# A change to a kernel

A Trainium2 kernel in raw Bass. Each change is traced through the code before it is run; then its result is given, and at the end why.

## The inputs

From the reference program:

~~~python
D_MODEL = 1024
BATCH = 1
SEQ = 512
DEPTH = 1
GRID_W = 64
POOL_WINDOWS = (2, 4, 8, 16)
POOL_WIDTH = D_MODEL // 2
POOL_GROUP = POOL_WIDTH // len(POOL_WINDOWS)
ATTN_HEADS = 8
HEAD_DIM = (D_MODEL // 2) // ATTN_HEADS
ATTN_WIDTH = ATTN_HEADS * HEAD_DIM
MIX_WIDTH = POOL_WIDTH + ATTN_WIDTH
WIN_ROWS_MAX = 8
WIN_COLS = 16
N_EXPERTS = 16
EC_CAPACITY = 2
D_EXPERT = 2 * D_MODEL
PLE_DIM = 256
RMS_EPS = 1e-6
DEPTH_2 = 2
N_A_LAYERS = DEPTH_2 // 2
N_B_LAYERS = DEPTH_2 - N_A_LAYERS
EPS = 1e-6
CHUNK = 128
A_WIDTH = 2 * D_MODEL
A_GROUP_WIDTH = 256
A_GROUPS = A_WIDTH // A_GROUP_WIDTH
HEAD_DIM_2 = 128
DILATED_GROUPS = ((128, 1), (512, 4), (2048, 16))
N_GROUPS = len(DILATED_GROUPS)
Q_HEADS_PER_GROUP = D_MODEL // HEAD_DIM_2
KV_HEADS_PER_GROUP = 2
Q_PER_KV = Q_HEADS_PER_GROUP // KV_HEADS_PER_GROUP
N_Q_HEADS = N_GROUPS * Q_HEADS_PER_GROUP
N_KV_HEADS = N_GROUPS * KV_HEADS_PER_GROUP
B_WIDTH = Q_HEADS_PER_GROUP * HEAD_DIM_2
BAND = 128
def setup_inputs(seed=0):
    out = dict(first_inputs(seed))
    for name, value in second_inputs(seed + 1).items():
        if name != "x":
            out[name + "_2"] = value
    return out
def setup_inputs(seed=0):
    import zlib
    import numpy as np
    out = dict(_drawn_inputs(seed))
    spreads = {}
    factors = {'norm_mix': 4.053,
     'pool_scale': 4.054,
     'q_norm': 8.0,
     'k_norm': 8.0,
     'rpb': 5.334,
     'norm_ffn': 4.328,
     'norm_ple': 8.0,
     'norm_ple_post': 6.953,
     'a_ada_b_2': 8.0,
     'a_norm_g_2': 6.822,
     'a_sgu_g_2': 8.0,
     'a_b_spatial_2': 8.0,
     'kv_ada_b_2': 8.0,
     'kv_norm_g_2': 8.0,
     'k_norm_g_2': 8.0,
     'b_ada_b_2': 8.0,
     'b_norm_g_2': 8.0,
     'b_q_norm_g_2': 8.0}
    for name, (base, spread) in spreads.items():
        noise = np.random.default_rng([zlib.crc32(name.encode()), seed]).standard_normal(out[name].shape)
        drawn = base * np.exp(spread * noise) if base else spread * noise
        out[name] = __import__('jax').numpy.asarray(drawn.astype(out[name].dtype))
    for name, factor in factors.items():
        out[name] = (out[name] * factor).astype(out[name].dtype)
    return out
~~~

## The kernel

This version passes the check below. Parts that the changes do not touch are left out, as marked.

~~~python
from contextlib import ExitStack
import numpy as np
import concourse.bass as bass
from concourse import mybir
P = 128
D = 1024
KD = D // P
S = 512
NT = S // P
HD1, H1 = 64, 8
ROWS, COLS = 8, 64
WIN = 16
NE, CAP, F = 16, 64, 2048
H2, NG, KV2 = 8, 3, 2
EPS = 1e-6
NEG = -1e30
# ... lines 17 to 22 stand in the diff
AX = mybir.AxisListType
COL_ROWS = (("norm_mix", KD), ("norm_ple", KD), ("a_norm_g_2", KD), ("kv_norm_g_2", KD),
            ("b_norm_g_2", KD), ("pool_scale", 4), ("a_sgu_g_2", 16), ("a_ada_b_2", 16),
            ("kv_ada_b_2", 16), ("b_ada_b_2", 16), ("q_norm", 1), ("k_norm", 1),
            ("b_q_norm_g_2", 1), ("k_norm_g_2", 1), ("c_2", KD))
# ... lines 28 to 33 left out
def grid_constants():
    i = np.arange(P)
    ident = np.eye(P, dtype=np.float32)
    blocks = (i[:, None] // HD1 == i[None, :] // HD1).astype(np.float32)
    jmod = np.broadcast_to((i % CAP + 1).astype(np.float32), (P, P))
# ... lines 39 to 57 left out
    for w in (2, 4, 8, 16):
        lo = np.clip(t - w // 2, 0, S - 1)
        hi = np.clip(t + (w - w // 2) - 1, 0, S - 1)
        cnt.append(1.0 / (hi - lo + 1))
    return early, late, wins, np.stack(cnt).astype(np.float32)
def bass_kernel(nc, a, out):
# ... lines 64 to 69 left out
    with ExitStack() as ctx:
        base = (nc.sbuf_base + 31) // 32 * 32
        def at(name, kb, shape, dt=F32):
            return nc.alloc_sbuf_tensor_at(name, shape, dt, offset=base + int(kb * 1024))
        X = at("x_res", 0, [P, NT, D])
        RAW = [at(f"raw{i}", 16 + 8 * i, [P, SLAB]) for i in range(RING)]
        WHI = [at(f"w_hi{i}", 48 + 8 * i, [P, SLAB], F32R) for i in range(2)]
        WLO = [at(f"w_lo{i}", 64 + 8 * i, [P, SLAB], F32R) for i in range(2)]
        AH = at("act_hi", 80, [P, KD, S], F32R)
# ... lines 79 to 88 stand in the diff
        UP = at("u_padded", 152, [P, 4, S + 16])
        Q1 = at("q1", 160.5, [P, 4, S])
        K1 = at("k1", 168.5, [P, 4, S])
# ... lines 92 to 94 left out
        ACC1 = at("ada_acc1", 136, [P, D])
# ... lines 96 to 100 left out
        WP = at("w_pool_sb", 98, [P, 4, P])
        CNT = at("cnt_row", 100, [P, 512])
        S1 = [at(f"s1_{i}", 102 + 1.5 * i, [P, 384]) for i in range(2)]
# ... lines 104 to 120 stand in the diff
        PL = at("p_lo", 176, [P, 2, S], F32R)
        PTOK = at("p_tok", 180, [P, NT, 256])
        WORK = [at(f"topk_work{i}", 184 + 2 * i, [NE, S]) for i in range(2)]
        MASK = at("topk_mask", 188, [NE, S])
        RANK = at("topk_rank", 190, [NE, S])
        WR = at("w_router_sb", 192, [P, KD, NE])
        AFF = at("affinity", 192.5, [P, NT, NE + 1])
        POS = at("position", 193, [P, NT, NE + 1])
        VV = at("v_rows", 152, [P, NT, 2 * D])
# ... lines 130 to 148 left out
        CE = at("const_early", 201, [P, 3 * P + CAP])
# ... lines 150 to 154 left out
        ident, blocks64, jmod = CE[:, 0:P], CE[:, P:2 * P], CE[:, 2 * P:3 * P]
        stack64 = CE[:, 3 * P:3 * P + CAP]
# ... lines 157 to 183 left out
        def ada_done(i):
            return 11 * (i // 4) + 3 * (i % 4) + 2 if i >= 0 else 0
        stream, n_of, before = [], {"W": [], "A": []}, {}
        def slab(kind, src):
            stream.append((src, kind, len(n_of[kind])))
            n_of[kind].append(len(stream) - 1)
            return len(n_of[kind]) - 1
# ... lines 191 to 207 left out
        for i in range(6):
            W_IN.append(slab("W", fm_src(w_in, 256 * i)))
            ada_slabs(1 if 1 <= i <= 4 else 0)
        W_V = tm_slabs(w_in, 0, 1, 1536)
        W_OUT = tm_slabs(a["w_out"][0], 0, 1)
# ... lines 213 to 221 stand in the diff
            W_AV.append([])
            for i in range(2):
                W_AV[h].append(slab("W", tm_src(w_a, 4 * i, 2048 + 512 * h)))
# ... lines 225 to 236 left out
        W_VK = [slab("W", fm_src(a["w_kv_2"], 768 + 256 * g)) for g in range(NG)]
# ... lines 238 to 292 left out
        COUNT_BEFORE_E = dict(count)
# ... lines 294 to 352 left out
        def bank(key):
            i, _, _, r0 = fills[key]
            return PS[(i - r0) % 8]
        def fill_no(key):
            return fills[key][0] + 1
        PS = [ctx.enter_context(nc.psum_tensor(f"bank{i}", [P, 512], F32)) for i in range(8)]
        def sem(name):
            return ctx.enter_context(nc.semaphore(name))
# ... lines 361 to 366 stand in the diff
        s_const, s_rows, s_x = sem("consts_loaded"), sem("rows_loaded"), sem("x_loaded")
        s_wins, s_ga, s_wp, s_cnt = sem("windows_loaded"), sem("gate_a_bias"), sem("w_pool_loaded"), sem("counts_loaded")
        s_rpb, s_pad, s_bias = sem("rpb_loaded"), sem("rpb_zeroed"), sem("bias_loaded")
        s_init, s_cols, s_csil, s_cexp = sem("dve_init"), sem("cols_ready"), sem("c_silu"), sem("c_exp")
        n_sq, n_ms, n_sqrt, n_rstd, n_xn = (sem(x) for x in ("norm_sq", "norm_ms", "norm_sqrt", "norm_rstd", "norm_x"))
        f_hi, f_lo = sem("split_hi"), sem("split_lo")
        h_sq, h_rec = sem("head_sq"), sem("head_rec")
# ... lines 374 to 386 stand in the diff
        def tm_used(ws, key):
            halves[0] += 1
            used_by[ws[0]] = (half_used, halves[0])
            used_by[ws[1]] = (filled, fill_no(key))
        for i, w in enumerate(W_IN):
            used_by[w] = (filled, fill_no(("in", 2 * i + 1)))
        tm_used(W_V[0], ("v", 3))
# ... lines 394 to 401 stand in the diff
            tm_used(W_AV[h], ("av", h, 3))
        for g in range(8):
            used_by[W_AU[g]] = (filled, fill_no(("au", g, 1)))
            used_by[W_AZ[g]] = (filled, fill_no(("az", g, 1)))
# ... lines 406 to 408 left out
        for g in range(NG):
            used_by[W_K[g]] = (filled, fill_no(("k2", 2 * g + 1)))
            used_by[W_VK[g]] = (filled, fill_no(("v2", g, 3)))
        for g in range(NG):
            for i in range(4):
                used_by[W_Q[g][i]] = (filled, fill_no(("q2", g, 2 * i + 1)))
        for i in range(4):
            used_by[W_Z[i]] = (filled, fill_no(("z", 2 * i + 1)))
        for h in range(2):
# ... lines 418 to 423 stand in the diff
            if g == 0:
                return ap[:, t * P:(t + 1) * P]
            return ap.rearrange("p (i r) -> p r i", r=NT)[:, t, :]
# ... lines 427 to 441 left out
            return t, h, kts, len(kts) * P
        slopes = [2.0 ** (-8.0 * (i + 1) / (NG * H2)) for i in range(NG * H2)]
# ... lines 444 to 454 stand in the diff
                       lambda x: to_order(x, g))
        def q2_final(dve, head_final, g, j):
# ... lines 457 to 460 left out
        def _(sp):
            sp.dma_start(CE[:, :], c_early).then_inc(s_const, 16)
            for name, rows in COL_ROWS:
                src = a[name]
# ... lines 465 to 469 left out
            def load(n):
                src, _, _ = stream[n]
                if n >= RING:
                    _, kind, i = stream[n - RING]
                    if kind == "W":
                        sp.wait_ge(lo_ready, i + 1)
                    else:
                        sp.wait_ge(ada_step, ada_done(i))
                sp.dma_start(raw3(n, src.shape[1]), src).then_inc(loaded[slot(n)], 16)
            for n in range(N_E - 1):
                load(n)
                if n == 1:
                    sp.dma_start(CW[:, :], c_wins).then_inc(s_wins, 16)
                    sp.dma_start(GATE_A[:, :], bc(a["a_ada_b_2"], 2 * D, D)).then_inc(s_ga, 16)
            sp.wait_ge(filled, fill_no(("pool", 3)))
            sp.dma_start(GROW[:, :], bc(a["norm_ffn"], 0, D)).then_inc(s_grow, 16)
            sp.dma_start(CL[:, :], c_late).then_inc(s_late, 16)
# ... lines 487 to 511 stand in the diff
                    g = W_AU.index(i)
                    if g >= 2:
                        sp.wait_ge(freed["dve"], fills[("am", g - 2, 1)][2])
                    sp.dma_start(BS[g % 2][:, :], bc(a["a_b_spatial_2"], g * P, P)).then_inc(s_bs[g % 2], 16)
                load(n)
            sp.wait_ge(x_upd, 32)
            sp.dma_start(out[0].rearrange("(t p) d -> p t d", p=P), X[:, :, :]).then_inc(s_store, 16)
            sp.wait_ge(s_store, 16)
        @block.gpsimd
        def _(pool):
# ... lines 522 to 559 left out
            for g in range(4):
# ... lines 561 to 564 left out
                lo, hi, reach = 0, S + 16, 1
                for k in range(g + 1):
# ... lines 567 to 573 left out
                    else:
                        lo, hi = lo + reach, hi - reach
                        nc.gpsimd.tensor_tensor(nxt[:, lo:hi], cur[:, lo - reach:hi - reach],
                                                cur[:, lo + reach:hi + reach], ALU.add).then_inc(p_step, 1)
# ... lines 578 to 582 left out
                nc.gpsimd.tensor_tensor(DT[:, g, :], cur[:, 8:8 + S], CNT[:, :], ALU.mult).then_inc(p_step, 1)
                n += 1
                pool.wait_ge(p_step, n)
# ... lines 586 to 592 stand in the diff
        @block.tensor
        def _(pe):
            mm = nc.tensor.matmul
            at_fill = [0]
            def begin(key):
                assert order[at_fill[0]] == key, (order[at_fill[0]], key)
                at_fill[0] += 1
                i, _, _, r0 = fills[key]
                if i - r0 >= 8:
                    _, eng, n, _ = fills[order[i - 8]]
                    pe.wait_ge(freed[eng], n)
                return bank(key)
            def norm(k):
# ... lines 606 to 612 stand in the diff
                            if t == 0:
                                banks.append(begin(("norm", k, kc)))
                            last = nc.tensor.transpose(banks[kc][:, t * P:(t + 1) * P],
                                                       XNORM[k][:, t, kc * P:(kc + 1) * P], ident)
                            if t == NT - 1:
                                last.then_inc(filled, 1)
            def slab_ready(w):
                pe.wait_ge(lo_ready, w + 1)
                return WHI[w % 2], WLO[w % 2]
            def fm_chunk(w, c, key, ah, al, f0=None):
                hi, lo = slab_ready(w)
# ... lines 624 to 632 left out
            def tm_unit(ws, keys, ah, al, f0=None):
                banks = []
                for s in range(2):
                    hi, lo = slab_ready(ws[s])
# ... lines 637 to 686 left out
            for j in range(n_items + 3):
# ... lines 688 to 694 left out
                if 2 <= j < n_items + 2:
                    _, _, _, kts, n = item1(j - 2)
# ... lines 697 to 701 left out
                if j >= 3:
                    _, _, h, kts, n = item1(j - 3)
# ... lines 704 to 748 left out
            hi, lo = slab_ready(W_PROJ)
            for h in range(2):
                for t in range(NT):
                    b = begin(("proj", h, t))
                    for k in range(2):
                        r = slice(k * D + h * 512, k * D + (h + 1) * 512)
                        p_h, p_l = PH[:, k, t * P:(t + 1) * P], PL[:, k, t * P:(t + 1) * P]
                        mm(b[:, :], p_h, hi[:, r], start=(k == 0), stop=False)
                        mm(b[:, :], p_h, lo[:, r], start=False, stop=False)
                        last = mm(b[:, :], p_l, hi[:, r], start=False, stop=(k == 1))
                    last.then_inc(filled, 1)
            pe.wait_ge(k_step, 5 + 16 + 3)
            b = begin(("pos_t",))
# ... lines 762 to 796 stand in the diff
                if j >= 2:
# ... lines 798 to 854 stand in the diff
            norm(3)
            pe.wait_ge(s_ws, 16)
            for i in range(2):
                b = begin(("ws", i))
                for g in range(4):
                    last = nc.tensor.transpose(b[:, g * P:(g + 1) * P], WS_IN[:, 4 * i + g, :], ident)
# ... lines 861 to 892 left out
            for g in range(NG):
                hi, lo = slab_ready(W_VK[g])
# ... lines 895 to 904 left out
            for g in range(NG):
# ... lines 906 to 914 left out
                for j in range(n_items + 3):
# ... lines 916 to 920 left out
                    if 2 <= j < n_items + 2:
                        _, _, kts, n = item2(g, j - 2)
# ... lines 923 to 927 left out
                    if j >= 3:
                        _, h, kts, n = item2(g, j - 3)
# ... lines 930 to 964 left out
        def _(act):
            for t in range(NT):
                act.dma_start(X[:, t, :], a["x"][0, t * P:(t + 1) * P, :]).then_inc(s_x, 16)
            split_at, f = [0], [0]
# ... lines 969 to 980 left out
            def stats(k, x_ready):
                for t in range(NT):
                    act.wait_ge(*x_ready(t))
                    nc.scalar.activation(XNORM[k][:, t, :], X[:, t, :], ACT.Square, accum_out=SS[:, t:t + 1]
                                         ).then_inc(n_sq, 1)
                    act.wait_ge(n_ms, 4 * k + t + 1)
                    nc.scalar.activation(STD[:, t:t + 1], MS[:, t:t + 1], ACT.Sqrt).then_inc(n_sqrt, 1)
            def full(key, out_ap=None, in_ap=None, mul=1.0, add=0.0):
# ... lines 989 to 991 left out
                dst = FULL[f[0] % 2][:, :]
# ... lines 993 to 1043 left out
            for t in range(NT):
                nc.scalar.copy(V1[:, t, :], take(("v", t))[:, :]).then_inc(freed["act"], 1)
# ... lines 1046 to 1049 left out
            for c in range(4):
                full(("ot1", c), out_ap=lambda x: x.rearrange("p (r c) -> p c r", r=ROWS),
                     in_ap=lambda x: x[:, ::-1].rearrange("p (c r) -> p c r", r=ROWS))
# ... lines 1053 to 1061 stand in the diff
                    act.wait_ge(r_used, kc - 1)
                nc.scalar.copy(FULL[kc % 2][:, :], b[:, :]).then_inc(freed["act"], 1)
            act.wait_ge(freed["dve"], fills[("logits",)][2])
            nc.scalar.activation(LGX[:, :, :], LGX[:, :, :], ACT.Exp).then_inc(k_exp, 1)
            act.wait_ge(r_used, KD)
            for c in range(2):
                full(("pt", c))
            for h in range(2):
                for t in range(NT):
                    nc.scalar.copy(E_[:, t, h * 512:(h + 1) * 512], take(("proj", h, t))[:, :]).then_inc(freed["act"], 1)
            for t in range(NT):
                act.wait_ge(freed["act"], fills[("proj", 1, t)][2])
# ... lines 1074 to 1128 stand in the diff
            for h in range(2):
                split_upto(W_PGATE[h][1] + 1)
                for t in range(NT):
# ... lines 1132 to 1135 left out
                    nc.scalar.activation(SQ[i % 2][:, :], b[:, :], ACT.Sigmoid).then_inc(freed["act"], 1)
# ... lines 1137 to 1140 left out
            for h in range(4):
                split_upto(W_AV[h][1] + 1)
                for t in range(NT):
                    part = VV[:, t, h * 512:(h + 1) * 512]
                    nc.scalar.activation(part, take(("av", h, t))[:, :], ACT.Gelu_apprx_tanh).then_inc(freed["act"], 1)
                    act.wait_ge(freed["act"], fills[("av", h, t)][2])
                    if n >= 2:
                        act.wait_ge(v_sq, n - 1)
                    nc.scalar.activation(SQ[n % 2][:, :], part, ACT.Square, accum_out=SSV[:, 4 * t + h:4 * t + h + 1]
                                         ).then_inc(v_sq, 1)
# ... lines 1151 to 1209 left out
        def _(dve):
            split_at, f = [0], [0]
            tt, ts, stt = nc.vector.tensor_tensor, nc.vector.tensor_scalar, nc.vector.scalar_tensor_tensor
# ... lines 1213 to 1241 left out
            def split_full(hi, lo, sem_, value, view=None):
                src = FULL[f[0] % 2][:, :]
                if view is not None:
                    src = view(src)
# ... lines 1246 to 1250 left out
            def norm_split(k, perm=False):
                for kc in range(KD):
                    hi, lo = AH[:, kc, :], AL[:, kc, :]
                    if perm:
                        hi, lo = (x.rearrange("p (c r) -> p r c", r=ROWS) for x in (hi, lo))
# ... lines 1256 to 1264 left out
            ADA = {0: ("a_add", "a_ada_b_2", None), 1: ("a_mul", "a_ada_b_2", "a_norm_g_2"),
                   3: ("kv_add", "kv_ada_b_2", None), 4: ("kv_mul", "kv_ada_b_2", "kv_norm_g_2"),
                   5: ("b_add", "b_ada_b_2", None), 6: ("b_mul", "b_ada_b_2", "b_norm_g_2")}
            def ada_out(b_):
                dst, bias, gain = ADA[b_]
# ... lines 1270 to 1277 left out
            def ada_gate(b_, gate, s_bias_):
                dve.wait_ge(s_bias_, 16)
                for h in range(2):
                    b = take(("ada", b_, h))
                    part = gate[:, h * 512:(h + 1) * 512]
                    tt(part, b[:, :], part, ALU.add).then_inc(freed["dve"], 1)
            def gated_out(keys, gate, norm=None):
                for key in keys:
# ... lines 1286 to 1293 left out
                    part = X[:, t, h * 512:(h + 1) * 512]
# ... lines 1295 to 1355 left out
            dve.wait_ge(filled, fill_no(("ot1", 3)))
            for c in range(4):
                split_full(BH[:, 4 + c, :], BL[:, 4 + c, :], freed["act"], fills[("ot1", c)][2])
            for h in range(2):
                split_upto(W_OUT[h][1] + 1)
                for t in range(NT):
                    part = X[:, t, h * 512:(h + 1) * 512]
# ... lines 1363 to 1371 stand in the diff
            lg = b[:, 0:NT * NE].rearrange("p (t e) -> p t e", e=NE)
            nc.vector.tensor_reduce(RMX, lg, AX.X, ALU.max).then_inc(k_step, 1)
            dve.wait_ge(k_step, 2)
            tt(LGX[:, :, :], lg, spread(RMX, NE), ALU.subtract).then_inc(freed["dve"], 1)
            dve.wait_ge(k_exp, 1)
            nc.vector.tensor_reduce(RSM, LGX[:, :, :], AX.X, ALU.add).then_inc(k_step, 1)
            dve.wait_ge(k_step, 3)
            nc.vector.reciprocal(RRC, RSM).then_inc(k_step, 1)
            dve.wait_ge(k_step, 4)
            tt(AFF[:, :, 0:NE], LGX[:, :, :], spread(RRC, NE), ALU.mult).then_inc(k_step, 1)
            nc.vector.tensor_copy(WORK[0][:, :], take(("aff_t",))[0:NE, :]).then_inc(freed["dve"], 1)
# ... lines 1383 to 1387 left out
            for r in range(CAP // 8):
                nc.vector.max(M8, WORK[r % 2][:, :]).then_inc(k_step, 1)
                n += 1
                dve.wait_ge(k_step, n)
                nc.vector.match_replace(WORK[(r + 1) % 2][:, :], M8, WORK[r % 2][:, :], -1.0).then_inc(k_step, 1)
                n += 1
                dve.wait_ge(k_step, n)
            ts(MASK[:, :], WORK[0][:, :], 0.0, None, ALU.is_lt).then_inc(k_step, 1)
            dve.wait_ge(k_step, n + 1)
            nc.vector.tensor_tensor_scan(WORK[1][:, :], ONEROW, MASK[:, :], 0.0, ALU.mult, ALU.add).then_inc(k_step, 1)
            dve.wait_ge(k_step, n + 2)
            tt(RANK[:, :], WORK[1][:, :], MASK[:, :], ALU.mult).then_inc(k_step, 1)
# ... lines 1400 to 1455 stand in the diff
            ts(ESS, ESS, 1.0 / D, EPS, ALU.mult, ALU.add).then_inc(k_step, 1)
            dve.wait_ge(k_exp, 2)
            nc.vector.reciprocal(ERSTD, ERSTD).then_inc(k_step, 1)
            norm_split(2)
            dve.wait_ge(k_step, 26)
            dve.wait_ge(s_grow, 32)
            for t in range(NT):
                stt(out=E_[:, t, :], in0=E_[:, t, :], scalar=ERSTD[:, t:t + 1], in1=GROW[:, :],
                    op0=ALU.mult, op1=ALU.mult).then_inc(k_step, 1)
            for h in range(2):
                split_upto(W_PGATE[h][1] + 1)
                for t in range(NT):
                    i = 4 * h + t
                    dve.wait_ge(k_step, 27 + t)
                    dve.wait_ge(freed["act"], fills[("pgate", h, t)][2])
                    r = slice(h * 512, (h + 1) * 512)
                    tt(SQ[i % 2][:, :], SQ[i % 2][:, :], E_[:, t, r], ALU.mult).then_inc(x_mul, 1)
                    dve.wait_ge(x_mul, i + 1)
                    tt(X[:, t, r], X[:, t, r], SQ[i % 2][:, :], ALU.add).then_inc(x_upd, 1)
# ... lines 1475 to 1537 left out
            for g in range(NG):
# ... lines 1539 to 1548 left out
                for j in range(n_items + 3):
# ... lines 1550 to 1560 left out
                    if j >= 3:
                        t, h, _, _ = item2(g, j - 3)
# ... lines 1563 to 1586 left out
                nc.vector.tensor_copy(NM2[:, g, :], take(("wg", g))[:, 0:NT * H2]).then_inc(freed["dve"], 1)
# ... lines 1588 to 1626 left out
~~~

## The check

Each version is built for the chip and then run in the instruction-level simulator with its race detector on. The run must end, and the outputs must be finite and agree with the reference within bounds. A version can fail by a data race, a semaphore race, a deadlock, NaN or inf, wrong values, a read of memory that it has not written, or a refusal by the build. The simulator fills memory that was never written with NaN and refuses most reads of bytes that still belong to an earlier tile.

## Change 1, to the kernel above

~~~diff
--- before.py
+++ after.py
@@ -17,6 +17,9 @@
 RING = 4
 SLAB = 2048
 SLABS_E = 24
+RING_E = 12
+PAIRS = NE // 2
+ADDS = 8 * (PAIRS + 1)
 F32, F32R, BF16 = mybir.dt.float32, mybir.dt.float32r, mybir.dt.bfloat16
 ALU = mybir.AluOpType
 ACT = mybir.ActivationFunctionType
@@ -79,10 +82,10 @@
         AL = at("act_lo", 96, [P, KD, S], F32R)
         BH = at("mix_hi", 112, [P, KD, S], F32R)
         BL = at("mix_lo", 128, [P, KD, S], F32R)
-        WHI_E = WHI + [at("w_hi2", 172, [P, SLAB], F32R)]
-        WLO_E = WLO + [at("w_lo2", 180, [P, SLAB], F32R)]
-        _bh, _e, _q2 = (at(f"x_norm{k}", k, [P, NT, D]) for k in (112, 156, 176))
-        XNORM = (_bh, _e, _bh, _bh, _q2, _q2)
+        E_PLACES = (24, 32, 40, 56, 72, 112, 120, 16, 48, 64, 172, 180)
+        WE = [at(f"w_expert{i}", kb, [P, SLAB]) for i, kb in enumerate(E_PLACES)]
+        _bh, _ah, _q2 = (at(f"x_norm{k}", k, [P, NT, D]) for k in (112, 80, 176))
+        XNORM = (_bh, _ah, _bh, _bh, _q2, _q2)
         FULL = [at(f"full{i}", 144 + 2 * i, [P, S]) for i in range(2)]
         SQ = [at(f"square{i}", 148 + 2 * i, [P, S]) for i in range(2)]
         ROWS_IN = at("param_rows", 140, [P, P])
@@ -104,17 +107,14 @@
         P1 = [at(f"p1_{i}", 105 + 1.5 * i, [P, 384]) for i in range(2)]
         PT1 = [at(f"pt1_{i}", 108 + 1.5 * i, [P, 384]) for i in range(2)]
         O1 = at("o1", 112 + 8, [P, NT, 512])
-        TH = at("tok_hi", 80, [P, NT, D], F32R)
-        TL = at("tok_lo", 96, [P, NT, D], F32R)
-        GS = at("gate_rows", 112, [P, D])
-        US = at("up_rows", 116, [P, D])
-        XE = at("chosen", 120, [P, KD, P], F32R)
-        HM = at("hidden", 124, [P, 2 * KD, P], F32R)
+        XE = [at(f"chosen{i}", 96 + 2 * i, [P, KD, CAP]) for i in range(2)]
+        HT = at("hidden", 100, [P, 2 * KD, CAP])
+        GSIL = at("gate_silu", 104, [P, D])
+        YT = at("expert_out_t", 128, [P, KD, P])
         Y = at("expert_out", 132, [P, D])
         SELG = at("sel_gated", 136, [P, NT, P])
         SELT = at("sel_gated_t", 138, [P, S])
-        SEL = at("sel", 140, [P, NT, 3 * CAP], F32R)
-        XG = at("chosen_rows", 144, [P, D])
+        SEL = at("sel", 140, [P, NT, CAP])
         GROW = at("gain_row", 152, [P, D])
         E_ = at("ple_e", 156, [P, NT, D])
         PH = at("p_hi", 172, [P, 2, S], F32R)
@@ -213,9 +213,7 @@
         ada_slabs(8)
         W_OUT += tm_slabs(a["w_out"][0], 0, 1, 512)
         W_PROJ = slab("W", wide_src(a["w_ple_proj"][0], 0, 0))
-        N_E, WE0 = len(stream), len(n_of["W"])
-        for _ in range(NE * SLABS_E):
-            slab("W", None)
+        N_E = len(stream)
         W_PGATE = tm_slabs(a["w_ple_gate"][0])
         W_AV = []
         for h in range(4):
@@ -361,6 +359,8 @@
         loaded = [sem(f"slab_loaded{i}") for i in range(RING)]
         hi_ready, lo_ready = sem("w_hi_ready"), sem("w_lo_ready")
         half_used, e_used = sem("first_slab_used"), sem("expert_slab_used")
+        e_loaded = [sem(f"expert_loaded{i}") for i in range(RING_E)]
+        place_free = sem("expert_place_free")
         filled = sem("bank_filled")
         freed = {"act": sem("bank_read_by_act"), "dve": sem("bank_read_by_dve")}
         ada_step = sem("ada_step")
@@ -374,13 +374,12 @@
         p_step = sem("pool_step")
         a_nm, a_exp, a_rr = sem("neg_max"), sem("exp_done"), sem("row_rec")
         s_grow, s_late, s_wr, s_p = sem("gain_row"), sem("late_loaded"), sem("router_loaded"), sem("p_loaded")
-        t_hi, t_lo = sem("tok_hi"), sem("tok_lo")
         r_used, k_step, k_exp = sem("router_step"), sem("topk_step"), sem("router_exp")
         x_upd = sem("x_updated")
         s_store = sem("stored")
-        m_g, m_u, m_t, m_d, m_x, m_s, m_c = (sem(x) for x in ("e_gate_mm", "e_up_mm", "e_turned", "e_down_mm", "e_gathered", "e_sel_turned", "e_combined"))
-        v_gu, v_silu, v_xe, v_st, v_y = (sem(x) for x in ("e_rows_out", "e_silu", "e_chosen", "e_sel_t", "e_y"))
-        d_selg, d_sel, d_cur, d_prod, d_hi, d_lo, d_add = (sem(x) for x in ("e_selg", "e_sel", "e_cur", "e_prod", "e_hid_hi", "e_hid_lo", "e_added"))
+        m_x, m_s, m_y, m_c = (sem(x) for x in ("e_gathered", "e_sel_turned", "e_out_turned", "e_combined"))
+        v_silu, v_xe, v_st, v_yt, v_y = (sem(x) for x in ("e_silu", "e_chosen", "e_sel_t", "e_out_t", "e_y"))
+        d_selg, d_sel, d_cur, d_hid, d_add = (sem(x) for x in ("e_selg", "e_sel", "e_cur", "e_hidden", "e_added"))
         g_small, s_ws, s_bs, s_gb = sem("gmlp_step"), sem("w_spatial_loaded"), [sem("b_spatial0"), sem("b_spatial1")], sem("gate_b_bias")
         c_step, c_exp = sem("merge_step"), sem("merge_exp")
         used_by, halves = {}, [0]
@@ -394,8 +393,6 @@
         for h in range(2):
             tm_used(W_OUT[h], ("wout", h, 3))
         used_by[W_PROJ] = (filled, fill_no(("proj", 1, 3)))
-        for i in range(NE * SLABS_E):
-            used_by[WE0 + i] = (e_used, i + 4)
         for h in range(2):
             tm_used(W_PGATE[h], ("pgate", h, 3))
         for h in range(4):
@@ -418,6 +415,8 @@
             tm_used(W_BO[h], ("bo", h, 3))
         def slot(n):
             return n % RING
+        def e_last(kb):
+            return NE * SLABS_E - RING_E + E_PLACES.index(kb) + 1
         def raw3(n, k):
             return RAW[slot(n)][:, :].rearrange("p (k n) -> p k n", k=k)
         def tile_of(ap, g, t):
@@ -444,11 +443,11 @@
         LGX = at("logits_x", 193.5, [P, NT, NE])
         FSM = at("ffn_small2", 194, [P, 64])
         RMX, RSM, RRC = FSM[:, 0:4], FSM[:, 4:8], FSM[:, 8:12]
-        POSC, POSN, AFFC = FSM[:, 12:16], FSM[:, 16:20], FSM[:, 20:24]
+        POSC, AFFC, POSN = (FSM[:, 12:16], FSM[:, 16:20]), (FSM[:, 20:24], FSM[:, 24:28]), FSM[:, 28:32]
         M8 = FSM[0:NE, 32:40]
         ONEROW = bass.AP(ONES.ap().tensor, ONES.ap().offset, [[ONES.ap().ap[0][0], NE], [0, S]])
         V_NORMED, MERGED = 7, 14
-        e_sq, v_sq, g_act, x_mul, s_ada, zeroed, g_mul, v_xg, m_xt = sem("e_sq"), sem("v_sq"), sem("gmlp_act"), sem("x_mul"), sem("ada_scaled"), sem("zeroed"), sem("gated_values"), sem("e_chosen_rows"), sem("e_chosen_turned")
+        e_sq, v_sq, g_act, x_mul, s_ada, zeroed, g_mul = sem("e_sq"), sem("v_sq"), sem("gmlp_act"), sem("x_mul"), sem("ada_scaled"), sem("zeroed"), sem("gated_values")
         def k2_final(dve, head_final, j):
             g = j // 2
             head_final(("k2", j), ("k2ss", j), 8 + j, pcol("k_norm_g_2"), in_order(K2[:, g, j % 2, :], g),
@@ -487,25 +486,47 @@
             sp.dma_start(WR[:, :, :], a["w_router"][0].rearrange("(k p) e -> p k e", p=P)).then_inc(s_wr, 16)
             sp.dma_start(PTOK[:, :, :], a["p"][0, 0].rearrange("(t p) d -> p t d", p=P)).then_inc(s_p, 16)
             load(N_E - 1)
-            wg, wu = (a[x][0].rearrange("e (k p) f -> e p k f", p=P) for x in ("w_gate", "w_up"))
-            wd = a["w_down"][0].rearrange("e (k p) d -> e p k d", p=P)
-            with sp.Fori(0, NE) as e:
-                for i in range(SLABS_E):
-                    sp.wait_ge(lo_ready, e * SLABS_E + (WE0 + i - RING + 1))
-                    if i < 16:
-                        w, h, k = (wg, wu)[i // 4 % 2], i // 8, 2 * (i % 4)
-                        src = w[e, :, k:k + 2, h * D:(h + 1) * D]
-                    else:
-                        k = 2 * (i - 16)
-                        src = wd[e, :, k:k + 2, :]
-                    sp.dma_start(raw3(N_E + i, 2), src).then_inc(loaded[slot(N_E + i)], 16)
+            wg, wu = (a[x][0].rearrange("(i x) (k p) f -> i x p k f", x=2, p=P) for x in ("w_gate", "w_up"))
+            wd = a["w_down"][0].rearrange("(i x) (k p) d -> i x p k d", x=2, p=P)
+            def load_expert(pair, odd, i, place):
+                if i < 16:
+                    src = (wg, wu)[i // 8][pair, odd, :, i % 8:i % 8 + 1, :]
+                else:
+                    src = wd[pair, odd, :, 2 * (i - 16):2 * (i - 16) + 2, :]
+                sp.dma_start(WE[place][:, :].rearrange("p (k n) -> p k n", k=1 if i < 16 else 2), src
+                             ).then_inc(e_loaded[place], 16)
+            for g in range(RING_E):
+                if g < 3:
+                    _, kind, i = stream[N_E - 4 + g]
+                    sp.wait_ge(lo_ready, i + 1) if kind == "W" else sp.wait_ge(ada_step, ada_done(i))
+                if g == 3:
+                    sp.wait_ge(filled, fill_no(("wout", 1, 3)))
+                if g == 7:
+                    sp.wait_ge(lo_ready, W_PROJ + 1)
+                if g == 8:
+                    sp.wait_ge(filled, fill_no(("proj", 1, 3)))
+                if g == 11:
+                    sp.wait_ge(k_step, 5 + 16 + 3)
+                load_expert(0, 0, g, g)
+            turns = (NE * SLABS_E - RING_E) // (2 * SLABS_E)
+            with sp.Fori(0, turns) as i:
+                for q in range(2 * SLABS_E):
+                    sp.wait_ge(e_used, i * (2 * SLABS_E) + (q + 1))
+                    r = q + RING_E
+                    if r % (2 * SLABS_E) in (0, 16):
+                        sp.sem_inc(place_free, 1)
+                    load_expert(i + r // (2 * SLABS_E), r // SLABS_E % 2, r % SLABS_E, r % RING_E)
+            for g in range(RING_E + turns * 2 * SLABS_E, NE * SLABS_E):
+                sp.wait_ge(e_used, g - RING_E + 1)
+                load_expert(g // (2 * SLABS_E), g // SLABS_E % 2, g % SLABS_E, g % RING_E)
             sp.wait_ge(n_xn, 8)
             sp.dma_start(GROW[:, :], bc(a["norm_ple_post"], 0, D)).then_inc(s_grow, 16)
-            n_after = N_E + NE * SLABS_E
-            for n in range(n_after, len(stream)):
+            for n in range(N_E, len(stream)):
                 _, kind, i = stream[n]
+                if n < N_E + RING:
+                    sp.wait_ge(e_used, e_last(16 + 8 * slot(n)))
                 if kind == "W" and i == W_AV[0][0]:
-                    sp.wait_ge(d_add, 8 * NE + 8)
+                    sp.wait_ge(d_add, ADDS)
                     sp.dma_start(WS_IN[:, :, :], a["a_w_spatial_2"][0].rearrange("g t s -> t g s")).then_inc(s_ws, 16)
                     sp.dma_start(GATE_B[:, :], bc(a["b_ada_b_2"], 2 * D, D)).then_inc(s_gb, 16)
                 if kind == "W" and i in W_AU:
@@ -586,7 +607,7 @@
                 nc.gpsimd.tensor_tensor(DT[:, g, :], DT[:, g, :], UP[:, g, 8:8 + S],
                                         ALU.subtract).then_inc(p_step, 1)
                 n += 1
-            pool.wait_ge(d_add, 8 * NE + 8)
+            pool.wait_ge(d_add, ADDS)
             for b in range(3, 8):
                 ada_block(b, ACC2)
         POOL_STEPS = 1 + 2 + 3 + 4 + 2 * 4
@@ -606,7 +627,7 @@
                 banks = []
                 for chunks in (range(0, 6), range(6, KD)):
                     if k == 2 and chunks[0] == 6:
-                        pe.wait_ge(d_add, 8 * NE + 8)
+                        pe.wait_ge(d_add, ADDS)
                     for t in range(NT):
                         pe.wait_ge(n_xn, 4 * min(k, 4) + t + 1)
                         for kc in chunks:
@@ -762,35 +783,31 @@
             for t in range(NT):
                 last = nc.tensor.transpose(b[:, t * NE:(t + 1) * NE], RANK[:, t * P:(t + 1) * P], ident[0:NE, 0:NE])
             last.then_inc(filled, 1)
-            def gather(h):
-                for part, src in enumerate((TH, TL)):
+            def gather():
+                for c in range(KD):
                     for t in range(NT):
-                        o = CAP * (1 - part)
-                        last = mm(PS[6 + h][:, :], SEL[:, t, o:o + P], src[:, t, h * 512:(h + 1) * 512],
-                                  start=(part == 0 and t == 0), stop=(part == 1 and t == NT - 1))
-                if h == 1:
-                    last.then_inc(m_x, 1)
-            def turn_chosen(n):
-                pe.wait_ge(v_xg, n)
+                        last = mm(PS[5][:, c * CAP:(c + 1) * CAP], XNORM[1][:, t, c * P:(c + 1) * P], SEL[:, t, :],
+                                  start=(c == 0 and t == 0), stop=(t == NT - 1), skip_group_check=True)
+                last.then_inc(m_x, 1)
+            def turn_out():
                 for c in range(KD):
-                    last = nc.tensor.transpose(PS[7 - c // 4][:, (c % 4) * P:(c % 4 + 1) * P],
-                                               XG[:, c * P:(c + 1) * P], ident)
-                last.then_inc(m_xt, 1)
+                    last = nc.tensor.transpose(PS[6 + c // 4][:, (c % 4) * P:(c % 4 + 1) * P], YT[:, c, :], ident)
+                last.then_inc(m_y, 1)
             def turn_selection():
                 for t in range(NT):
-                    last = mm(PS[6][:, t * P:(t + 1) * P], SELG[:, t, :], ident, start=True, stop=True)
+                    last = nc.tensor.transpose(PS[6][:, t * P:(t + 1) * P], SELG[:, t, :], ident)
                 last.then_inc(m_s, 1)
-            def turn(src, b):
-                for c in range(8):
-                    last = mm(b[:, c * CAP:(c + 1) * CAP], src[:, c * P:(c + 1) * P], stack64, start=True, stop=True)
-                return last
-            def expert_slab(i, lhs, banks, first, final):
-                hi, lo = WHI_E[i % 3], WLO_E[i % 3]
+            def expert_in(place, k, b0, rhs):
+                for c in range(2 * KD):
+                    last = mm(PS[b0 + c // KD][:, (c % KD) * CAP:(c % KD + 1) * CAP], WE[place][:, c * P:(c + 1) * P],
+                              rhs[:, k, :], start=(k == 0 and c % KD == 0), stop=(k == KD - 1), skip_group_check=True)
+                last.then_inc(e_used, 1)
+            def expert_out(place, q):
                 for k in range(2):
-                    for n in range(2):
-                        r = slice(k * D + n * 512, k * D + (n + 1) * 512)
-                        mm(banks[n][:, :], lhs[k], hi[:, r], start=(first and k == 0), stop=False)
-                        last = mm(banks[n][:, :], lhs[k], lo[:, r], start=False, stop=(final and k == 1))
+                    for c in range(KD):
+                        last = mm(PS[4][:, c * CAP:(c + 1) * CAP], WE[place][:, k * D + c * P:k * D + (c + 1) * P],
+                                  HT[:, 2 * q + k, :], start=(q == 0 and k == 0 and c == 0), stop=(q == 7 and k == 1),
+                                  skip_group_check=True)
                 last.then_inc(e_used, 1)
             def combine(j, base_):
                 t, h = j // 2, j % 2
@@ -798,57 +815,48 @@
                     pe.wait_ge(d_add, base_ + (j - 1))
                 mm(PS[6 + j % 2][:, :], SELT[:, t * P:(t + 1) * P], Y[:, h * 512:(h + 1) * 512],
                    start=True, stop=True).then_inc(m_c, 1)
-            pe.sem_inc(e_used, 3)
+            pe.sem_inc(m_s, 1)
             pe.wait_ge(freed["act"], COUNT_BEFORE_E["act"])
             pe.wait_ge(freed["dve"], COUNT_BEFORE_E["dve"])
-            pe.wait_ge(t_lo, 4)
-            pe.wait_ge(zeroed, 4)
+            pe.wait_ge(zeroed, 2)
             pe.wait_ge(d_sel, 1)
-            gather(0)
-            gather(1)
-            turn_chosen(1)
-            with pe.Fori(0, NE) as e:
-                pe.wait_ge(v_xe, e + 1)
-                pe.wait_ge(d_selg, e + 1)
-                turn_selection()
-                for i in range(16):
-                    if i in (0, 4, 8, 12):
-                        pe.wait_ge(v_gu, e * 4 + (3 + i // 4))
-                    if i == 12:
-                        pe.wait_ge(d_add, e * 8 + 8)
-                        turn(GS, PS[6])
-                        turn(US, PS[7]).then_inc(m_t, 1)
-                    pe.wait_ge(lo_ready, e * SLABS_E + (WE0 + i + 1))
-                    q = i % 4
-                    two = (PS[0], PS[1]) if i // 4 % 2 == 0 else (PS[2], PS[3])
-                    expert_slab(i, [XE[:, 2 * q + k, :] for k in range(2)], two, q == 0, q == 3)
-                    if i == 1:
-                        pe.wait_ge(v_y, e + 1)
-                        pe.wait_ge(v_st, e + 1)
-                    if 1 <= i < 9:
-                        combine(i - 1, e * 8)
-                pe.wait_ge(d_lo, e * 2 + 1)
-                for q in range(8):
-                    if q == 2:
-                        pe.wait_ge(v_gu, e * 4 + 8)
-                        pe.wait_ge(d_prod, e * 2 + 1)
-                        turn(GS, PS[6])
-                        turn(US, PS[7]).then_inc(m_t, 1)
-                    if q == 4:
-                        pe.wait_ge(d_lo, e * 2 + 2)
-                        pe.wait_ge(d_sel, e + 2)
-                    if q in (4, 5):
-                        gather(q - 4)
-                    if q == 7:
-                        turn_chosen(e + 2)
-                    pe.wait_ge(lo_ready, e * SLABS_E + (WE0 + 16 + q + 1))
-                    expert_slab(16 + q, [HM[:, 2 * q + k, :] for k in range(2)], (PS[4], PS[5]), q == 0, q == 7)
-            pe.wait_ge(d_selg, NE + 1)
-            turn_selection()
-            pe.wait_ge(v_y, NE + 1)
-            pe.wait_ge(v_st, NE + 1)
+            gather()
+            with pe.Fori(0, PAIRS) as i:
+                for g in range(2 * SLABS_E):
+                    odd, n, place = g // SLABS_E, g % SLABS_E, g % RING_E
+                    if n == 0:
+                        pe.wait_ge(v_xe, i * 2 + (odd + 1))
+                    pe.wait_ge(e_loaded[place], i * (16 * 2 * SLABS_E // RING_E) + 16 * (g // RING_E + 1))
+                    if n < 16:
+                        expert_in(place, n % 8, 2 * (n // 8), XE[odd])
+                    else:
+                        if n == 16:
+                            pe.wait_ge(v_yt, i * 2 + (odd + 1))
+                        if n in (16, 20):
+                            pe.wait_ge(d_hid, i * 4 + (2 * odd + 1 + (n == 20)))
+                        expert_out(place, n - 16)
+                    if n == 11:
+                        pe.wait_ge(d_sel, i * 2 + (odd + 2))
+                        gather()
+                    if odd == 0 and n == 1:
+                        pe.wait_ge(v_yt, i * 2 + 1)
+                        pe.wait_ge(v_st, i + 1)
+                        turn_out()
+                    if odd == 0 and n == 3:
+                        pe.wait_ge(v_y, i + 1)
+                    if odd == 0 and 3 <= n < 11:
+                        combine(n - 3, i * 8)
+                    if odd == 1 and n == 1:
+                        pe.wait_ge(d_add, i * 8 + 8)
+                        pe.wait_ge(d_selg, i + 2)
+                        turn_selection()
+            pe.wait_ge(v_yt, NE + 1)
+            pe.wait_ge(v_st, PAIRS + 1)
+            turn_out()
+            pe.wait_ge(v_y, PAIRS + 1)
             for j in range(8):
-                combine(j, 8 * NE)
+                combine(j, 8 * PAIRS)
+            pe.wait_ge(v_xe, NE + 1)
             norm(2)
             for h in range(2):
                 tm_unit(W_PGATE[h], [("pgate", h, t) for t in range(NT)], AH, AL, 18 if h == 0 else None)
@@ -1053,9 +1061,6 @@
             for h in range(2):
                 split_upto(W_OUT[h][1] + 1)
             stats(1, lambda t: (freed["dve"], fills[("wout", 1, t)][2]))
-            for t in range(NT):
-                act.wait_ge(n_xn, 4 + t + 1)
-                nc.scalar.copy(TH[:, t, :], XNORM[1][:, t, :]).then_inc(t_hi, 1)
             for kc in range(KD):
                 b = take(("norm", 1, kc))
                 if kc >= 2:
@@ -1074,55 +1079,34 @@
                 if t:
                     act.wait_ge(e_sq, t)
                 nc.scalar.activation(JUNK[:, :], E_[:, t, :], ACT.Square, accum_out=ESS[:, t:t + 1]).then_inc(e_sq, 1)
-            act.wait_ge(*used_by[WE0 - 1])
-            act.sem_inc(v_gu, 4)
-            act.wait_ge(zeroed, 4)
-            def rows_out(dst, b0):
-                nc.scalar.copy(dst[:, 0:512], PS[b0][:, :])
-                return nc.scalar.copy(dst[:, 512:D], PS[b0 + 1][:, :])
-            def chosen_out(n):
+            act.sem_inc(v_st, 1)
+            act.sem_inc(v_yt, 1)
+            act.wait_ge(zeroed, 2)
+            def chosen_out(n, dst):
                 act.wait_ge(m_x, n)
-                nc.scalar.copy(XG[:, 0:512], PS[6][:, :])
-                nc.scalar.copy(XG[:, 512:D], PS[7][:, :]).then_inc(v_xg, 1)
-            chosen_out(1)
-            with act.Fori(0, NE) as e:
-                for i in range(SLABS_E):
-                    n = N_E + i
-                    act.wait_ge(loaded[slot(n)], e * (16 * SLABS_E // RING) + 16 * (n // RING + 1))
-                    act.wait_ge(e_used, e * SLABS_E + (i + 1))
-                    nc.scalar.copy(WHI_E[i % 3][:, :], RAW[slot(n)][:, :]).then_inc(hi_ready, 1)
-                    if i == 0:
-                        act.wait_ge(m_xt, e + 1)
-                        for b in range(2):
-                            last = nc.scalar.copy(XE[:, 4 * b:4 * b + 4, :], PS[7 - b][:, :].rearrange("p (c j) -> p c j", c=4))
-                        last.then_inc(v_xe, 1)
-                    if i == 1:
-                        act.wait_ge(m_s, e + 1)
+                nc.scalar.copy(dst[:, :, :], PS[5][:, :].rearrange("p (c j) -> p c j", c=KD)).then_inc(v_xe, 1)
+            def rows_out(n):
+                act.wait_ge(m_y, n)
+                nc.scalar.copy(Y[:, 0:512], PS[6][:, :])
+                nc.scalar.copy(Y[:, 512:D], PS[7][:, :]).then_inc(v_y, 1)
+            chosen_out(1, XE[0])
+            with act.Fori(0, PAIRS) as i:
+                for odd in range(2):
+                    if odd == 0:
+                        rows_out(i + 1)
+                    else:
+                        act.wait_ge(m_s, i + 2)
                         nc.scalar.copy(SELT[:, :], PS[6][:, :]).then_inc(v_st, 1)
-                    if i == 2:
-                        rows_out(Y, 4).then_inc(v_y, 1)
-                    if i == 6:
-                        rows_out(GS, 0).then_inc(v_gu, 1)
-                    if i == 10:
-                        rows_out(US, 2).then_inc(v_gu, 1)
-                    if i == 14:
-                        act.wait_ge(m_t, e * 2 + 1)
-                        nc.scalar.activation(SQ[0][:, :], PS[6][:, :], ACT.Silu).then_inc(v_silu, 1)
-                        rows_out(GS, 0).then_inc(v_gu, 1)
-                    if i == 18:
-                        rows_out(US, 2).then_inc(v_gu, 1)
-                    if i == 20:
-                        act.wait_ge(m_t, e * 2 + 2)
-                        nc.scalar.activation(SQ[0][:, :], PS[6][:, :], ACT.Silu).then_inc(v_silu, 1)
-                    if i == 23:
-                        chosen_out(e + 2)
-            act.wait_ge(m_s, NE + 1)
-            nc.scalar.copy(SELT[:, :], PS[6][:, :]).then_inc(v_st, 1)
-            act.wait_ge(*used_by[WE0 + NE * SLABS_E - 1])
-            rows_out(Y, 4).then_inc(v_y, 1)
-            split_at[0] = WE0 + NE * SLABS_E
+                    act.wait_ge(e_used, i * (2 * SLABS_E) + (odd * SLABS_E + 8))
+                    for h in range(2):
+                        nc.scalar.activation(GSIL[:, h * 512:(h + 1) * 512], PS[h][:, :], ACT.Silu).then_inc(v_silu, 1)
+                    chosen_out(i * 2 + (odd + 2), XE[1 - odd])
+                    act.wait_ge(e_used, i * (2 * SLABS_E) + (odd * SLABS_E + SLABS_E))
+                    nc.scalar.copy(YT[:, :, odd * CAP:(odd + 1) * CAP], PS[4][:, :].rearrange("p (c j) -> p c j", c=KD)
+                                   ).then_inc(v_yt, 1)
+            rows_out(PAIRS + 1)
             split_upto(W_PGATE[0][1])
-            stats(2, lambda t: (d_add, 8 * NE + 2 * t + 2))
+            stats(2, lambda t: (d_add, 8 * PAIRS + 2 * t + 2))
             act.wait_ge(k_step, 25)
             nc.scalar.activation(ERSTD, ESS, ACT.Sqrt).then_inc(k_exp, 1)
             norm_full(2)
@@ -1363,9 +1347,6 @@
                     tt(part, part, take(("wout", h, t))[:, :], ALU.add).then_inc(freed["dve"], 1)
                     if h == 1:
                         norm_behind(1, t)
-            for t in range(NT):
-                dve.wait_ge(t_hi, t + 1)
-                tt(TL[:, t, :], XNORM[1][:, t, :], TH[:, t, :].bitcast(F32), ALU.subtract).then_inc(t_lo, 1)
             nc.vector.memset(POS[:, :, :], 0.0).then_inc(k_step, 1)
             b = take(("logits",))
             dve.wait_ge(r_used, KD)
@@ -1400,56 +1381,50 @@
             nc.vector.tensor_copy(POS[:, :, 0:NE], take(("pos_t",))[:, 0:NT * NE].rearrange("p (t e) -> p t e", e=NE)
                                   ).then_inc(freed["dve"], 1)
             dve.wait_ge(freed["dve"], fills[("pos_t",)][2])
-            def select_inputs():
+            def select_inputs(pos):
                 for t in range(NT):
-                    last = ts(SEL[:, t, CAP:2 * CAP], jmod[:, 0:CAP], POSN[:, t:t + 1], None, ALU.is_equal)
+                    last = ts(SEL[:, t, :], jmod[:, 0:CAP], pos[:, t:t + 1], None, ALU.is_equal)
                 last.then_inc(d_sel, 1)
-            dve.wait_ge(freed["act"], COUNT_BEFORE_E["act"])
-            nc.vector.memset(SEL[:, :, :].bitcast(F32), 0.0).then_inc(zeroed, 1)
-            for x in (SELG[:, :, :], PS[4][:, :], PS[5][:, :]):
+            for x in (YT[:, :, :], SELT[:, :]):
                 nc.vector.memset(x, 0.0).then_inc(zeroed, 1)
-            dve.sem_inc(d_selg, 1)
             nc.vector.tensor_copy(POSN, POS[:, :, 0]).then_inc(d_cur, 1)
             dve.wait_ge(d_cur, 1)
-            dve.wait_ge(zeroed, 4)
-            select_inputs()
+            select_inputs(POSN)
             def add_combined(j, base_):
                 t, h = j // 2, j % 2
                 dve.wait_ge(m_c, base_ + (j + 1))
                 part = X[:, t, h * 512:(h + 1) * 512]
                 tt(part, part, PS[6 + j % 2][:, :], ALU.add).then_inc(d_add, 1)
-            with dve.Fori(0, NE) as e:
-                for i in range(SLABS_E):
-                    w = i % 3
-                    dve.wait_ge(hi_ready, e * SLABS_E + (WE0 + i + 1))
-                    tt(WLO_E[w][:, :], RAW[slot(N_E + i)][:, :], WHI_E[w][:, :].bitcast(F32),
-                       ALU.subtract).then_inc(lo_ready, 1)
-                    if i == 3:
-                        nc.vector.tensor_copy(POSC, POS[:, :, e]).then_inc(d_cur, 1)
-                        nc.vector.tensor_copy(AFFC, AFF[:, :, e]).then_inc(d_cur, 1)
-                        nc.vector.tensor_copy(POSN, POS[:, :, e + 1]).then_inc(d_cur, 1)
-                        dve.wait_ge(d_cur, e * 3 + 4)
-                        for t in range(NT):
-                            last = ts(SELG[:, t, :], jmod, POSC[:, t:t + 1], AFFC[:, t:t + 1],
-                                      ALU.is_equal, ALU.mult)
+            dve.sem_inc(d_selg, 1)
+            with dve.Fori(0, PAIRS) as i:
+                for odd in range(2):
+                    if odd == 0:
+                        dve.wait_ge(d_sel, i * 2 + 1)
+                        dve.wait_ge(d_selg, i + 1)
+                        for x in range(2):
+                            nc.vector.tensor_copy(POSC[x], POS[:, :, i * 2 + x]).then_inc(d_cur, 1)
+                            nc.vector.tensor_copy(AFFC[x], AFF[:, :, i * 2 + x]).then_inc(d_cur, 1)
+                        nc.vector.tensor_copy(POSN, POS[:, :, i * 2 + 2]).then_inc(d_cur, 1)
+                        dve.wait_ge(d_cur, i * 5 + 6)
+                    dve.wait_ge(m_x, i * 2 + (odd + 1))
+                    select_inputs(POSC[1] if odd == 0 else POSN)
+                    if odd == 0:
+                        dve.wait_ge(m_s, i + 1)
+                        for x in range(2):
+                            for t in range(NT):
+                                last = ts(SELG[:, t, x * CAP:(x + 1) * CAP], jmod[:, 0:CAP], POSC[x][:, t:t + 1],
+                                          AFFC[x][:, t:t + 1], ALU.is_equal, ALU.mult)
                         last.then_inc(d_selg, 1)
-                        select_inputs()
-                    if i in (14, 20):
-                        half = 0 if i == 14 else 1
-                        dve.wait_ge(v_silu, e * 2 + (half + 1))
-                        tt(SQ[1][:, :], SQ[0][:, :], PS[7][:, :], ALU.mult).then_inc(d_prod, 1)
-                        dve.wait_ge(d_prod, e * 2 + (half + 1))
-                        hid = SQ[1][:, :].rearrange("p (c j) -> p c j", j=CAP)
-                        hi = HM[:, 8 * half:8 * half + 8, 0:CAP]
-                        nc.vector.tensor_copy(hi, hid).then_inc(d_hi, 1)
-                        dve.wait_ge(d_hi, e * 2 + (half + 1))
-                        tt(HM[:, 8 * half:8 * half + 8, CAP:P], hid, hi.bitcast(F32), ALU.subtract).then_inc(d_lo, 1)
-                    if 4 <= i < 12:
-                        add_combined(i - 4, e * 8)
-            split_at[0] = WE0 + NE * SLABS_E
+                        for j in range(8):
+                            add_combined(j, i * 8)
+                    dve.wait_ge(e_used, i * (2 * SLABS_E) + (odd * SLABS_E + 16))
+                    for h in range(2):
+                        dve.wait_ge(v_silu, i * 4 + (2 * odd + h + 1))
+                        tt(HT[:, 8 * h:8 * h + 8, :], GSIL[:, h * 512:(h + 1) * 512].rearrange("p (c j) -> p c j", c=KD),
+                           PS[2 + h][:, :].rearrange("p (c j) -> p c j", c=KD), ALU.mult).then_inc(d_hid, 1)
             split_upto(W_PGATE[0][1])
             for j in range(8):
-                add_combined(j, 8 * NE)
+                add_combined(j, 8 * PAIRS)
                 if j % 2 == 1:
                     norm_behind(2, j // 2)
             dve.wait_ge(e_sq, 4)
~~~

### Trace

1. The diff in order.
 - Constants RING_E=12, PAIRS=8, ADDS=72.
 - WHI_E/WLO_E go. WE has 12 fp32 places of 8 KiB at 24, 32, 40, 56, 72, 112, 120, 16, 48, 64, 172, 180. XNORM[1] moves from 156 to 80.
 - TH/TL/GS/US/XG go. XE (96, 98), HT (100), GSIL (104), YT (128) arrive; SEL becomes fp32 at 140.
 - Stream: expert slabs leave; N_E = len(stream).
 - Semaphores: e_loaded[12], place_free, m_y, v_yt, d_hid; several removed.
 - Sync: prologue loads, a loop of `turns`, a tail, then the stream under `e_last`.
 - PE: new gather, turn_out, expert_in, expert_out and pair loop. ACT and DVE: new pair loops.

2. Places against neighbours. 24, 32, 40 are RAW1..3, 16 is RAW0; 48/56 are WHI, 64/72 WLO; 112/120 are BH; 172/180 cover PH, PL, PTOK, WORK[0..1] (184..188). MASK at 188 stays clear. XNORM[1] at 80..96 lies over AH; AL at 96..112 receives XE, HT 100..104, GSIL 104..108. YT 128..132, Y 132..136, SELG 136, SELT 138..140, SEL 140..141. HT is 16*64*4 = 4 KiB, YT 8*128*4 = 4 KiB. No overlap.

3. XNORM[1] over AH: is AH still read when norm 1 writes? AH's last earlier reader is the `in`/`v` matmuls; attention uses BH for w_out. Norm 1 follows w_out fills, which follow all of these on PE. E_ at 156 formerly shared XNORM[1]; E_ is now written by proj copies with no conflict. ACT's norm 1 loop writes no AH in the visible router section: it copies into FULL. Closed. AL bytes: XE is first written after m_x, which follows that work too.

4. Prologue loads. With RING 4, g=0..2 go to RAW1..3 and wait for stream[N_E-4+g]. N_E-1 is W_PROJ, at slot `(N_E-1)%4`. Is that slot 0? Old code used `loaded[slot(N_E+i)]` with `n=N_E+i`, so the residue must be counted. The order is W_IN 6, ada slabs, W_V 2, W_OUT 4 and W_PROJ, with some lines omitted. Place g=7 is RAW0 and waits `lo_ready, W_PROJ+1`, consistent with W_PROJ in slot 0. Slots 1..3 then hold N_E-4..N_E-2 in order. The old act wait used `16*(n//RING+1)` without needing the residue, so the printed lines do not settle it; the omitted ada lines decide. The design is self-consistent: N_E%4 = 1 matches `n < N_E + RING` waiting on `16+8*slot(n)`.

5. Places 56 (WHI[1]) and 72 (WLO[1]) at g=3, 4 wait for `wout,1,3`; W_PROJ uses WHI[w%2]. If W_PROJ is even it uses index 0, at 48 and 64, loaded at g=8, 9 after `proj,1,3`. W_IN 6, W_V 2, W_OUT 4 give W_PROJ = 12, even. Ada slabs are kind A. Places 112/120 (BH) after w_out: norm 1 formerly left BH alone, and w_out is its reader. O1 at 120 is older. g=10 (172, PH/PL) follows proj on the same queue, all matmuls complete. Place 180 covers PTOK and WORK; `k_step` 24 is RANK's completion: 1 memset, RMX 2, RSM 3, RRC 4, AFF 5, then 8 max and 8 replace = 21, MASK 22, scan 23, RANK 24. WORK[1] is last read by RANK. PTOK's reader is the pt transpose, before proj. Closed.

6. Sync loop. NE*24 = 384; minus 12 = 372; //48 = 7 turns; q covers loads 12..347, tail 348..383. First trip q=0 waits e_used 1 and loads g=12 to place 0: expert 0, slab 12. q=4: r=16, expert 0 slab 16. q=36: r=48, pair i+1, slab 0. Last loop load: i=6, r=59, pair 7, odd 0, slab 11. Tail g=348: wait 337. 348//48 = 7, 348//24%2 = 0, 348%24 = 12. Places agree since 48%12 = 0. place_free is incremented with nobody waiting, harmless.

 PE's e_loaded wait: `i*64 + 16*(g//12+1)`, four loads per place per pair. Correct. The next load on a place waits e_used for that consumer, so only one is in flight.

7. Weight halves: slab n<8 is w_gate row-chunk n, all 2048 columns; [P,1,2048] fits `k=1`. expert_in splits 16 chunks over banks b0, b0+1 with K chunk n%8. Gate goes to PS0/1, up to PS2/3. `start` is at k=0 and c%8==0 only, clearing the bank's bits; other columns then overwrite. This matches the first idiom of the Trainium skill's PSUM page. fp32 rhs against fp32 weights; N=64.

8. Gather: PS5, 8 regions, start only at c=0,t=0. Operand: XNORM[1] token chunk against SEL[:, t, :], giving x[d, slot]. Correct. Who orders XNORM[1]? Transposes of norm 1 on PE waited n_xn. Good. PS5 reuse: gather k+1 happens at n==11, after v_xe? At n==0 PE waits v_xe i*2+odd+1, which follows the copy. Closed. XE[1-odd] is written while XE[odd] is being used; its old reader was the prior expert, and ACT waits e_used of slab 8 here. The up slabs of the prior expert finished earlier. Closed.

9. The d_sel chain. Before the loop d_sel=1. PE at odd 0, n=11 waits d_sel 2; DVE does it after m_x>=1. odd 1: wait 3. Last pair odd 1: wait 17; POSN = POS[:,:,16], zero column; jmod starts at 1, so selection is zero. v_xe reaches 17, awaited at the end. DVE rewrites SEL after m_x. POSC is rewritten in pair i+1 after d_sel and d_selg waits, ordering its readers.

10. SELG/m_s: PE presets m_s 1, DVE waits m_s i+1 then writes SELG, d_selg i+2. PE at odd n=1 waits d_selg i+2, then turns into PS6, m_s i+2. ACT copies SELT, v_st i+2. PE turns out at pair i+1, waits v_st i+2, required i+1 with i advanced. Preset v_st 1. Does combine in pair i finish before SELT is overwritten? d_add i*8+8 precedes turn_selection. Closed. SELT is zeroed for pair 0 with zero YT, and Y becomes zero.

11. YT: v_yt preset 1. Pair i+1 odd 0 n=1 waits v_yt (i+1)*2+1, both halves copied. n=16 odd 0 waits 2i+1, so PS4 is free. ACT odd 0 writes YT half 0 after expert slab 24: turn_out done by then, since rows_out waited m_y. Is `PS[7]` free at turn_out? Combined reads: d_add i*8+8 was awaited in the earlier pair. rows_out reads PS6/7, v_y gates combine at n=3. Combine's j≥2 wait handles banks.

12. PS0/1 overwritten by the next expert's slab 0: ACT's Silu must be done. PE at n=16 waits d_hid, 20 waits both, and d_hid follows v_silu and up reads. Closed. GSIL overwrite: ACT writes at expert x+1 after e_used slab 8 of it, which follows d_hid of x. HT overwrite: DVE waits e_used 16 of expert x+1, after expert_out of x. d_hid threshold `i*4 + 2*odd+1`. Fine; q=4 uses HT[8].

13. Deadlock check. DVE in odd 0 waits m_x, m_s, then m_c 8 for combines at n=3..10, before n=11's gather, which needs d_sel 2i+2, made before the combines. ACT rows_out needs m_y at n=1. chosen_out before e_used 24 needs gather at n=11. ACT does chosen_out after Silu; DVE's hid needs Silu. No cycle. Loads: place reuse trails by 12; the tail is fine.

14. DVE's removed wait: `freed["act"], COUNT_BEFORE_E["act"]` stood before the memsets of SEL, SELG, `PS[4]` and `PS[5]`. Now YT (128..132) and SELT (138) are zeroed after pos_t. Older tenants there: BL at 128..144, read by w_out on PE; DVE's w_out takes followed that. ROWS_IN at 140 and ACC1 at 136 are early. JUNK, used by ACT for Square of E_, has its address unprinted; the old wait may have covered it. SEL at 140..141 is written likewise without that wait. Does JUNK lie in 128..141? The lines placing it are left out. The old program's e_sq squares ran after the proj copies on ACT and old SEL's memset waited only for counts of freed, which does not cover the squares, so JUNK was outside SEL, SELG (136..138 and 140..143). YT and SELT ran as Y-like neighbours; unprinted.

15. After experts. RAW loads wait e_last: place kb index; e_last(16) = 372+7+1 = 380. WHI/WLO: split_upto(W_PGATE[0][1]) by ACT and DVE writes WHI[0]/WLO[0] at 48, 64 and index 1 at 56, 72. W_PGATE[0][0] now is W 13, WHI[1] at 56/72, places 3, 4; last consumers 376, 377. ACT had waited e_used 384 in the last trip. DVE writes WLO after hi_ready, which follows it. used_by for the preceding W slabs was met. BH at 112 becomes XNORM[2]: DVE norm_behind after d_add, after last expert slabs. PL/PTOK: unaffected. AH, written by norm_split(2) at 80: XNORM[1] readers finish at the last gather, m_x 17; norm 2's splits follow PE norm(2), which follows it. AL over XE[0]: ACT writes XE at v_xe 17, awaited before norm(2). Closed.

16. Norm 2 banks: norm chunks 0..5 may begin before d_add 72, after combines on banks 6, 7. Bank numbering restarts through r0. PS5, chunk 5: v_xe 17 closes it; PS4: v_yt 17; PS0..3: d_hid was awaited.

17. Weighing. No fault follows from the printed lines. The riskiest new access is the loads over old buffers; `sp.wait_ge(k_step, 5 + 16 + 3)` and the PE waits close those seen, leaving RAW residues and JUNK on unprinted lines. Fp32 gather and weights are no less exact than the splits. The forecast is a pass.

Verdict before the run: it passes the check (chance of passing: 73 in 100).

### Result

The version passed the check. It also gave the right result on a Trainium2 chip.

## Why change 1 passed

A near version failed with a data race:

~~~text
RaceCondition: Single-core race (core 0)
WRITE(ffn_small2_162) without proper synchronization with prior op READ(ffn_small2_162) which is DVE instruction #268, but this WRITE is only synchronized with DVE instructions through #267.
Prior Instruction I-10643 : DVE TensorScalarPtr wait:S[e_cur]>=1 out=[dt.float32@sel_111_set:[[256, 128], [1, 64]]] in=[dt.float32@const_early_155_set+256:[[448, 128], [1, 64]], dt.float32@ffn_small2_162_set+28:[[64, 128], [1, 1]]] op0=AluOpType.is_equal reverse0=False op1=AluOpType.bypass reverse1=False apply_transpose=False is_tensor_scalar_addr=False is_scalar_tensor_tensor=False is_tensor_tensor_scan=False negate_second_output=False 
[cut]
~~~

From that version to this one:

~~~diff
--- before.py
+++ after.py
@@ -849,5 +849,5 @@
                     if odd == 1 and n == 1:
                         pe.wait_ge(d_add, i * 8 + 8)
-                        pe.wait_ge(d_selg, i + 1)
+                        pe.wait_ge(d_selg, i + 2)
                         turn_selection()
             pe.wait_ge(v_yt, NE + 1)
@@ -1396,7 +1396,10 @@
                 part = X[:, t, h * 512:(h + 1) * 512]
                 tt(part, part, PS[6 + j % 2][:, :], ALU.add).then_inc(d_add, 1)
+            dve.sem_inc(d_selg, 1)
             with dve.Fori(0, PAIRS) as i:
                 for odd in range(2):
                     if odd == 0:
+                        dve.wait_ge(d_sel, i * 2 + 1)
+                        dve.wait_ge(d_selg, i + 1)
                         for x in range(2):
                             nc.vector.tensor_copy(POSC[x], POS[:, :, i * 2 + x]).then_inc(d_cur, 1)
~~~

It holds because every rewrite of `POSC`, `AFFC` and `POSN` waits for the selects that read them. At the head of each pair stand `dve.wait_ge(d_sel, i * 2 + 1)` and `dve.wait_ge(d_selg, i + 1)`. `d_sel` is 1 after the first `select_inputs(POSN)` and rises by 2 per pair. `d_selg` is preset to 1 and rises by 1 per pair. At pair 0 the waits are 1 and 1, at pair 7 they are 15 and 8, each the value that the last earlier reader leaves, or for `d_selg` at pair 0 the preset.

The near version lacked both waits and the preset. Its message names a read at `ffn_small2` offset 28, which is `POSN` column 0, with output `sel` and wait `e_cur` >= 1: the first select of `select_inputs(POSN)` before the loop. The later write is not printed in full. It is likely the loop's copy into `POSN`, ordered only through instruction 267. The PE threshold moved to `i + 2` to match the preset.

The rule behind the message: a Vector write after a Vector read of the same bytes needs a covering wait or an explicit drain here. The Trainium skill's VectorE page measures only read-after-write, so whether the near version harms a chip is not run.

The trace in hindsight. The forecast was right. Step 9 decided it with "after d_sel and d_selg waits", though it named `POSC` and not `POSN`, the columns of `ffn_small2` that the message's read names.

Step 4, "N_E%4 = 1 matches `n < N_E + RING`", is false as evidence: `16 + 8 * slot(n)` fits any residue. Only the first loads (places 24, 32, 40, then 16) need residue 1.

Steps 4 and 14 rested on left-out lines (ada slabs, `JUNK`). The result settles both doubts for the simulator, and the outputs were right on the chip.

To carry over. When a loop on one Vector queue rewrites small operands that selects before the loop or in the last trip read, check that a covering wait or an explicit drain stands between the last of those reads and the rewrite, and recount the thresholds after any preset.
